# A change to a kernel

A Trainium2 kernel in raw Bass. Each change is traced through the code before it is run; then its result is given, and at the end why.

## The inputs

From the reference program:

~~~python
D_MODEL = 1024
BATCH = 1
SEQ = 1024
DEPTH = 2
DEC_BATCH = 1
DEC_SEQ = 32
PAST_LEN = 256
CHUNK = 64
N_MIXERS = 2
N_HEADS = 16
HEAD_DIM = D_MODEL // N_HEADS
PAST_CHUNKS = 8
REACH = PAST_CHUNKS * CHUNK
BAND = (PAST_CHUNKS + 1) * CHUNK
MAX_REL = 128
N_REL = 2 * MAX_REL + 1
MLP_BLOCK = 128
GMLP_WIDTH = D_MODEL
N_GROUPS = 16
GROUP_DIM = GMLP_WIDTH // N_GROUPS
D_FF = 2816
CONV_W = 3
N_A = (DEPTH + 1) // 2
N_B = DEPTH // 2
EPS = 1e-6
NEG = -1e30
kernel_name = "hybrid_chunk_band_attn_gmlp_convffn_step"
_drawn_inputs = setup_inputs
def setup_inputs(seed: int = 0) -> dict:
    key = jax.random.key(seed)
    ks = jax.random.split(key, 24)
    nrm = lambda k, shp, s: jax.random.normal(k, shp, jnp.float32) * s
    ca = min(REACH, PAST_LEN)
    return {
        "x_prompt": nrm(ks[0], (BATCH, SEQ, D_MODEL), 1.0),
        "x_sample": nrm(ks[1], (DEC_BATCH, DEC_SEQ, D_MODEL), 1.0),
        "cache_a_k": nrm(ks[2], (N_A, DEC_BATCH, ca, N_HEADS, HEAD_DIM), 1.0),
        "cache_a_v": nrm(ks[3], (N_A, DEC_BATCH, ca, N_HEADS, HEAD_DIM), 1.0),
        "state_ffn_conv": nrm(ks[4], (DEPTH, DEC_BATCH, CONV_W - 1, 2 * D_FF), 1.0),
        "ln_mix": 1.0 + nrm(ks[5], (DEPTH, D_MODEL), 0.05),
        "ln_ffn": 1.0 + nrm(ks[6], (DEPTH, D_MODEL), 0.05),
        "ln_final": 1.0 + nrm(ks[7], (D_MODEL,), 0.05),
        "a_w_qkv": nrm(ks[8], (N_A, D_MODEL, 3 * D_MODEL), D_MODEL ** -0.5),
        "a_rel_bias": nrm(ks[9], (N_A, N_HEADS, N_REL), 0.5),
        "a_w_o": nrm(ks[10], (N_A, D_MODEL, D_MODEL), D_MODEL ** -0.5),
        "b_w_in": nrm(ks[11], (N_B, D_MODEL, 2 * GMLP_WIDTH), D_MODEL ** -0.5),
        "b_v_norm": 1.0 + nrm(ks[12], (N_B, GMLP_WIDTH), 0.05),
        "b_w_s": nrm(ks[13], (N_B, N_GROUPS, MLP_BLOCK, MLP_BLOCK), MLP_BLOCK ** -0.5),
        "b_bias_s": 1.0 + nrm(ks[14], (N_B, N_GROUPS, MLP_BLOCK), 0.1),
        "b_w_out": nrm(ks[15], (N_B, GMLP_WIDTH, D_MODEL), GMLP_WIDTH ** -0.5),
        "f_w_up": nrm(ks[16], (DEPTH, D_MODEL, 2 * D_FF), D_MODEL ** -0.5),
        "f_conv_w": nrm(ks[17], (DEPTH, CONV_W, 2 * D_FF), CONV_W ** -0.5),
        "f_conv_b": nrm(ks[18], (DEPTH, 2 * D_FF), 0.02),
        "f_w_down": nrm(ks[19], (DEPTH, D_FF, D_MODEL), D_FF ** -0.5),
    }
def setup_inputs(seed=0):
    import zlib
    import numpy as np
    out = dict(_drawn_inputs(seed))
    spreads = {}
    factors = {'f_conv_b': 2.792}
    for name, (base, spread) in spreads.items():
        noise = np.random.default_rng([zlib.crc32(name.encode()), seed]).standard_normal(out[name].shape)
        drawn = base * np.exp(spread * noise) if base else spread * noise
        out[name] = __import__('jax').numpy.asarray(drawn.astype(out[name].dtype))
    for name, factor in factors.items():
        out[name] = (out[name] * factor).astype(out[name].dtype)
    return out
~~~

## The kernel

This version passes the check below. Parts that the changes do not touch are left out, as marked.

~~~python
from contextlib import ExitStack
import concourse.bass as bass
from concourse import mybir
F32 = mybir.dt.float32
F32R = mybir.dt.float32r
ALU = mybir.AluOpType
ACT = mybir.ActivationFunctionType
AX = mybir.AxisListType
P = 128
BANK = 512
EPS = 1e-6
NEG = -1e30
def build(nc, x_prompt, x_sample, cache_a_k, cache_a_v, state_ffn_conv, ln_mix, ln_ffn, ln_final,
# ... lines 14 to 17 left out
    SEQ, D = x_prompt.shape[1:]
    DEC = x_sample.shape[1]
    DEPTH = ln_mix.shape[0]
    HEADS, HD = cache_a_k.shape[3:]
    PAST = cache_a_k.shape[2]
# ... lines 23 to 27 left out
    KT = D // P
    GAP = 2
    TW = SEQ + DEC
    SMP = SEQ
    AW = TW + 2 * GAP
    CH = [(0, 352), (352, 352), (704, TW - 704)]
    NCH = len(CH)
    CONV_N = [352, 352, TW + GAP - 704]
    NB = SEQ // P
    BLOCKS = [(P * b, P) for b in range(NB)] + [(SMP, DEC)]
    CK = 64
    VAR = 3 * CK
    REV = 2 * P + CK
# ... lines 41 to 48 left out
    def sem(name):
        return ctx.enter_context(nc.semaphore(name))
    def hold(name, shape, dt=F32):
        return ctx.enter_context(nc.sbuf_tensor(name, shape, dt))
# ... lines 53 to 57 left out
    ones = hold("ones", [P, P])
    gains = hold("gains", [P, 5 * KT])
    taps = [hold(f"taps{i}", [P, 6, CT]) for i in range(DEPTH)]
    raw0 = hold("raw0", [P, 2048])
    w_hi = [hold(f"w_hi{i}", [P, 1024], F32R) for i in range(2)]
    w_lo = [hold(f"w_lo{i}", [P, 1024], F32R) for i in range(2)]
    psum = ctx.enter_context(nc.psum_tensor("psum", [P, 8, BANK], F32))
    squares = hold("squares", [P, 2, 352])
# ... lines 66 to 68 left out
    def region(*allocs):
        with ExitStack() as local:
            return [local.enter_context(nc.sbuf_tensor(*a)) for a in allocs]
    xin, par_rows = region(("xin", [P, NB + 1, D], F32), ("par_rows", [P, 7, P], F32))
# ... lines 73 to 99 left out
    bias_scratch = nc.dram_tensor("bias_scratch", [HEADS, CK, REV], F32, kind="Internal").ap()
    o_scratch = nc.dram_tensor("o_scratch", [2, PAIRS - 1, P, TW], F32R, kind="Internal").ap()
    def at_least(engine, semaphore, value):
        if not isinstance(value, int) or value > 0:
            engine.wait_ge(semaphore, value)
    passed = sem("passed")
    def stand(engine):
        engine.sem_inc(passed, 1)
# ... lines 108 to 114 left out
    def linear(pe, out, hi, lo, c, norm=None, tiles=range(KT), stop=True, gated=False):
        for k in tiles:
            if norm is not None:
                pe.wait_ge(Norm.lo, norm.tiles + KT * c + k + 1)
            if gated:
                pe.wait_ge(gs_lo, KT * c + k + 1)
            cut = slice(k * P, (k + 1) * P)
            last = product(pe, out, (hi[:, cut], lo[:, cut]), (chunk(gx_hi[:, k, :], c), chunk(gx_lo[:, k, :], c)),
                           k == 0, k == tiles[-1] and stop)
        return last
# ... lines 125 to 128 left out
    class Norm:
        def __init__(self, index, which, x_ready, split=True):
# ... lines 131 to 145 left out
        def act_tile(self, act, c, d):
# ... lines 147 to 151 left out
            act.activation(squares[:, k % 2, :CH[c][1]], chunk(x[:, d, :], c), ACT.Square).then_inc(self.squared, 1)
# ... lines 153 to 155 left out
        def dve_tile(self, dve, c, d):
            if self.split:
                dve.wait_ge(self.hi, self.tiles + KT * c + d + 1)
                dve.scalar_tensor_tensor(chunk(gx_lo[:, d, :], c), chunk(x[:, d, :], c), self.gain(d),
                                         chunk(gx_hi[:, d, :], c), ALU.mult, ALU.subtract).then_inc(self.lo, 1)
# ... lines 161 to 171 left out
        SPREAD = ((0, SEQ // 2, P, 6), (SEQ // 2, SEQ, P, 7), (SMP, TW, DEC, 6))
        def pe_columns(self, pe):
            pe.wait_ge(self.added, self.sums + KT * NCH)
            for b, (start, n) in enumerate(BLOCKS):
                mm = pe.matmul(psum[:n, 7, 2 * b:2 * b + 2], total[:, start:start + n], ones[:, 0:2],
                               start=True, stop=True)
            mm.then_inc(self.c_sum, 1)
        def dve_columns(self, dve):
            dve.wait_ge(self.c_sum, self.nth + 1)
            sums = psum[:, 7, :2 * (NB + 1)].rearrange("p (b i) -> p b i", i=2)
            for rows, cut in self.COLS:
                dve.tensor_scalar(rs_col[rows, cut], sums[rows, cut, 0], 1.0 / D, EPS, ALU.mult, ALU.add)\
                    .then_inc(self.c_mean, 1)
            for k, (rows, cut) in enumerate(self.COLS):
                dve.wait_ge(self.c_root, 2 * self.nth + k + 1)
                dve.reciprocal(rs_col[rows, cut], rs_col[rows, cut]).then_inc(self.c_inv, 1)
# ... lines 188 to 191 left out
        def act_roots(self, act):
            for k, (rows, cut) in enumerate(self.COLS):
                act.wait_ge(self.c_mean, 2 * self.nth + 2)
                act.activation(rs_col[rows, cut], rs_col[rows, cut], ACT.Sqrt).then_inc(self.c_root, 1)
        def pe_spread(self, pe, parts):
            for j in parts:
# ... lines 198 to 201 left out
                pe.matmul(psum[:, bank, :b - a], ones[:n, :], total[:n, a:b], start=True, stop=True)\
                    .then_inc(self.c_spread, 1)
        def act_spread(self, act, parts):
            for j in parts:
                a, b, n, bank = self.SPREAD[j]
                act.wait_ge(self.c_spread, 3 * self.nth + j + 1)
                act.activation(rstd[:, a:b], psum[:, bank, :b - a], ACT.Copy).then_inc(self.c_ready, 1)
        def rstd_wait(self, engine, c):
            parts = max(j for j, (a, b, _, _) in enumerate(self.SPREAD) if a < CH[c][0] + CH[c][1])
            engine.wait_ge(self.c_ready, 3 * self.nth + parts + 1)
# ... lines 212 to 220 left out
    NB_COLS = [[(slice(0, P), slice(0, NB_HALF))],
               [(slice(0, P), slice(NB_HALF, NB)), (slice(0, DEC), slice(NB, NB + 1))]]
    NB_AT = [0, 1, 3]
    def nb_columns(pe, g):
        pe.wait_ge(at_added, WO_DONE)
        pe.wait_ge(Norm.added, KT * (NCH - 1 + g))
        for b in NB_BLOCKS[g]:
            start, n = BLOCKS[b]
            mm = pe.matmul(psum[:n, 7, 2 * b:2 * b + 2], total[:, start:start + n], ones[:, 0:2], start=True, stop=True)
        mm.then_inc(nb_sum, 1)
    def nb_inverse(dve, g):
        dve.wait_ge(nb_sum, g + 1)
        sums = psum[:, 7, :2 * (NB + 1)].rearrange("p (b i) -> p b i", i=2)
        for rows, cut in NB_COLS[g]:
            dve.tensor_scalar(rs_col[rows, cut], sums[rows, cut, 0], 1.0 / D, EPS, ALU.mult, ALU.add)\
                .then_inc(nb_mean, 1)
        for k, (rows, cut) in enumerate(NB_COLS[g]):
            dve.wait_ge(nb_root, NB_AT[g] + k + 1)
            dve.reciprocal(rs_col[rows, cut], rs_col[rows, cut]).then_inc(nb_inv, 1)
# ... lines 240 to 244 left out
    def nb_roots(act, g):
        for k, (rows, cut) in enumerate(NB_COLS[g]):
            act.wait_ge(nb_mean, NB_AT[g + 1])
            act.activation(rs_col[rows, cut], rs_col[rows, cut], ACT.Sqrt).then_inc(nb_root, 1)
    def nb_spreads(pe, parts):
        for j in parts:
# ... lines 251 to 254 left out
            pe.matmul(psum[:, bank, :b - a], ones[:n, :], total[:n, a:b], start=True, stop=True).then_inc(nb_spread, 1)
    def nb_rstd(act, parts):
        for j in parts:
            a, b, n, bank = Norm.SPREAD[j]
            act.wait_ge(nb_spread, j + 1)
            act.activation(rstd[:, a:b], psum[:, bank, :b - a], ACT.Copy).then_inc(nb_ready, 1)
    x_in = [sem(f"x_in{b}") for b in range(NB + 1)]
    gains_in = sem("gains_in")
    par_in = sem("par_in")
    consts = sem("consts")
    eps_set = sem("eps_set")
    x_turned = sem("x_turned")
    x_act = sem("x_act")
    x_dve = sem("x_dve")
    par_turned = sem("par_turned")
    par_done = sem("par_done")
    LAST_BLOCK = [max(b for b in range(NB + 1) if BLOCKS[b][0] < CH[c][0] + CH[c][1]) for c in range(NCH)]
    FIRST = [(u, c) for c in range(NCH) for u in (0, 1)] + [(2, c) for c in range(NCH)]
    ACT_HALVES = 3
    def turned_by_dve(b):
        return b + 1 if b < ACT_HALVES else ACT_HALVES + 2 * (b - ACT_HALVES + 1)
    def x0_ready(engine, c, d):
        engine.wait_ge(x_act, min(LAST_BLOCK[c] + 1, ACT_HALVES))
        engine.wait_ge(x_dve, turned_by_dve(LAST_BLOCK[c]))
        if c == 0 and d == 0:
            engine.wait_ge(consts, 3)
            engine.wait_ge(par_done, 1)
    norm_a = Norm(0, 0, x0_ready)
# ... lines 283 to 289 left out
    FIRST_COLS = [[(slice(0, P), slice(0, 3))], [(slice(0, P), slice(3, 6))],
                  [(slice(0, P), slice(6, NB)), (slice(0, DEC), slice(NB, NB + 1))]]
    FIRST_AT = [0, 1, 2, 4]
    FIRST_CUT = [(0, 3 * P), (3 * P, 6 * P), (6 * P, TW)]
    def first_square(act, b):
        n = BLOCKS[b][1]
        act.wait_ge(x_in[b], 16)
        at_least(act, first_sq, b)
        junk = bias[:n, :, :, :].rearrange("p i h v -> p (i h v)")
        act.activation(junk, xin[:n, b, :], ACT.Square, accum_out=rs_col[:n, b:b + 1]).then_inc(first_sq, 1)
    def first_means(dve, g):
        dve.wait_ge(first_sq, min(3 * g + 3, NB + 1))
        for rows, cut in FIRST_COLS[g]:
            dve.tensor_scalar(rs_col[rows, cut], rs_col[rows, cut], 1.0 / D, EPS, ALU.mult, ALU.add)\
                .then_inc(first_mean, 1)
    def first_roots(act, g):
        for k, (rows, cut) in enumerate(FIRST_COLS[g]):
            act.wait_ge(first_mean, FIRST_AT[g] + k + 1)
            act.activation(rs_col[rows, cut], rs_col[rows, cut], ACT.Sqrt).then_inc(first_root, 1)
    def first_inverse(dve, g):
        for k, (rows, cut) in enumerate(FIRST_COLS[g]):
            dve.wait_ge(first_root, FIRST_AT[g] + k + 1)
            dve.reciprocal(rs_col[rows, cut], rs_col[rows, cut]).then_inc(first_inv, 1)
        dve.wait_ge(first_inv, FIRST_AT[g + 1])
        for b in range(3 * g, min(3 * g + 3, NB + 1)):
            start, n = BLOCKS[b]
            op = dve.tensor_scalar(total[:n, start:start + n], ident[:n, :n], rs_col[:n, b:b + 1], None, ALU.mult)
        op.then_inc(first_diag, 1)
    def first_spreads(pe, g):
        a, b = FIRST_CUT[g]
        pe.wait_ge(first_diag, g + 1)
        at_least(pe, first_ready, g)
        last = min(b, SEQ)
        mm = pe.matmul(psum[:, 4, :last - a], ones[:, :], total[:, a:last], start=True, stop=True)
        if b > SEQ:
            mm = pe.matmul(psum[:, 4, SEQ - a:b - a], ones[:DEC, :], total[:DEC, SEQ:b], start=True, stop=True)
        mm.then_inc(first_spread, 1)
    def first_rstd(act, g):
# ... lines 328 to 343 stand in the diff
            sp.dma_start(par_rows[:CT, 2 + 3 * i, :],
                         f_conv_w[i, 2].rearrange("(t p) -> t p", p=P)).then_inc(par_in, 16)
            sp.dma_start(par_rows[CT:2 * CT, 2 + 3 * i, :],
                         f_conv_b[i].rearrange("(t p) -> t p", p=P)).then_inc(par_in, 16)
            sp.dma_start(par_rows[:2 * CT, 3 + 3 * i, :],
                         state_ffn_conv[i, 0].rearrange("j (t p) -> (j t) p", p=P)).then_inc(par_in, 16)
        load_unit(sp, 0, 3, qkv_unit(0, 0))
        sp.wait_ge(rel_out, 16)
# ... lines 352 to 362 stand in the diff
        pool.memset(ident[:, :], 0.0).then_inc(consts, 1)
        pool.wait_ge(consts, 1)
        pool.affine_select(out=ident[:, :], in_=ident[:, :], compare_op=ALU.not_equal, fill=1.0, base=0,
# ... lines 366 to 374 stand in the diff
        pe.wait_ge(x_in[b], 16)
        for half in range(2):
            if half == 0:
                at_least(pe, x_act, min(b - 1, ACT_HALVES))
            if b >= 2 and (half == 1 or b - 2 >= ACT_HALVES):
                pe.wait_ge(x_dve, turned_by_dve(b - 2))
            for j in range(4):
                d = 4 * half + j
                last = pe.transpose(psum[:, half + 2 * (b % 2), j * P:j * P + n],
                                    xin[:n, b, d * P:(d + 1) * P], ident[:n, :n])
            last.then_inc(x_turned, 1)
    def turned(b, half):
        start, n = BLOCKS[b]
        src = psum[:, half + 2 * (b % 2), :].rearrange("p (j n) -> p j n", j=4)[:, :, :n]
        return x[:, 4 * half:4 * half + 4, start:start + n], src
    def turn_params(pe, i):
        pe.wait_ge(consts, 2)
        if i == 0:
            pe.wait_ge(gains_in, 16 * 3)
            pe.transpose(psum[:, 5, :5 * KT], par_rows[:5 * KT, 0, :], ident[:5 * KT, :5 * KT]).then_inc(par_turned, 1)
# ... lines 395 to 400 stand in the diff
        mm.then_inc(par_turned, 1)
    def copy_params(act, i):
        act.wait_ge(par_turned, i + 1)
        if i == 0:
            dst, src = gains[:, :], psum[:, 5, :5 * KT]
        else:
# ... lines 407 to 491 stand in the diff
    qkv_done = sem("qkv_done")
    lin_out = sem("lin_out")
    qk_done = sem("qk_done")
    biased = sem("biased")
    max_done = sem("max_done")
    exp_done = sem("exp_done")
    inv_done = sem("inv_done")
    p_done = sem("p_done")
    t_done = sem("t_done")
# ... lines 501 to 513 left out
    rel_in = sem("rel_in")
    rel_done = sem("rel_done")
# ... lines 516 to 521 left out
    STEPS = NB + 1
    BURST = NCH * KT
    HEAD_ROWS = [slice(0, CK), slice(CK, P)]
    LAST, LAST_PAR = PAIRS - 1, (PAIRS - 1) % 2
    ALL = STEPS * PAIRS
    def step_of(g):
        return divmod(g, STEPS)
# ... lines 529 to 536 left out
    T_PAIR = groups_to(STEPS)
    def turned_to(g):
        return T_PAIR * (g // STEPS) + groups_to(g % STEPS)
    TURN_BANK = [GROUP_BANK[i] for g in range(ALL) for i in range(len(key_groups(g % STEPS)))]
    def bank_free(n):
        return max([j for j in range(max(0, n - 4), n) if TURN_BANK[j] == TURN_BANK[n]], default=-1) + 1
    def window(s):
        return (P * key_blocks(s)[0], P * len(key_blocks(s))) if s < NB else (0, PAST + DEC)
    def rows_of(s):
        return P if s < NB else DEC
    def key_rows(s, kb):
        return P if s < NB or kb < 2 else DEC
# ... lines 549 to 552 left out
    B_PAIR = biases_to(STEPS)
# ... lines 554 to 560 left out
    def biased_to(g):
        return B_PAIR * (g // STEPS) + biases_to(g % STEPS)
# ... lines 563 to 565 left out
            return psum[:, 2 * h:2 * h + 2, :n // 2]
        return psum[:rows_of(s), 2 * h, :n]
    def both_scores(s):
        n = window(s)[1]
        if n > BANK:
            return psum[:, :4, :n // 2].rearrange("p (h i) n -> p h i n", h=2)
        return psum[:rows_of(s), 0:4:2, :n]
    def load_bias(sp, t, par):
        for h, half in enumerate(HEAD_ROWS):
            src = bass.AP(bias_scratch.tensor, 2 * CK * REV * t + P - 1, [[REV - 1, CK], [CK * REV, 2], [1, VAR]])
# ... lines 576 to 581 stand in the diff
        dve.tensor_tensor(w_lo[n % 2][:, :], raw0[:, 1024 * (n % 2):1024 * (n % 2) + 1024], w_hi[n % 2][:, :],
                          ALU.subtract).then_inc(at_lo, 1)
    WO = QKV0 + 3 * LAST
    WO_ROWS = KT
    RAW1_UNIT = WO + 2 * KT + 5
    LATE_SLOT = WO + 3 * KT - 1
    UNITS = WO + 3 * KT + 1
    def unit_slot(n):
        return n % 2 if n < LATE_SLOT else 2 + n - LATE_SLOT
    def unit_raw(n):
        raw = raw0 if n < RAW1_UNIT else raw1
        return raw[:, 1024 * (n % 2):1024 * (n % 2) + 1024]
    def unit_loaded(n):
        if n < RAW1_UNIT:
            return at_raw[n % 2], 16 * (n // 2 + 1)
        return at_raw1[n % 2], 16 * ((n - RAW1_UNIT) // 2 + 1)
    def unit_act(act, n):
        act.wait_ge(*unit_loaded(n))
        act.activation(f_hi[unit_slot(n)][:, :], unit_raw(n), ACT.Copy).then_inc(at_hi, 1)
    def unit_dve(dve, n):
        dve.wait_ge(at_hi, n + 1)
        dve.tensor_tensor(f_lo[unit_slot(n)][:, :], unit_raw(n), f_hi[unit_slot(n)][:, :],
                          ALU.subtract).then_inc(at_lo, 1)
    def unit_src(n):
        if n < WO:
            t, k = divmod(n - QKV0, 3)
            return qkv_unit(2 - k, t + 1)
# ... lines 609 to 613 left out
    def load_units(sp, units):
        for n in units:
            if n < RAW1_UNIT + 2:
                sp.wait_ge(at_lo, n - 1 if n < RAW1_UNIT else n - 3)
            if n == RAW1_UNIT:
                attention_read(sp)
            if n >= RAW1_UNIT + 2:
                sp.wait_ge(at_lo, n - 1)
            src, raw = unit_src(n), unit_raw(n)
            if src.shape[0] != P:
                src = src.rearrange("(k p) n -> p k n", p=P)
                raw = raw.rearrange("p (k n) -> p k n", k=KT)
            sp.dma_start(raw, src).then_inc(unit_loaded(n)[0], 16)
    def attention_read(engine):
        engine.wait_ge(o_out, ALL)
        engine.wait_ge(k_out, 32 * PAIRS)
        engine.wait_ge(v_out, 32 * PAIRS)
    def load_unit(sp, n_mod, count, src):
        at_least(sp, at_lo, count - 2)
        if not isinstance(count, int):
            stand(sp)
        raw = raw0[:, 1024 * n_mod:1024 * n_mod + 1024]
        if src.shape[0] != P:
            src = src.rearrange("(k p) n -> p k n", p=P)
            raw = raw.rearrange("p (k n) -> p k n", k=KT)
        sp.dma_start(raw, src).then_inc(at_raw[n_mod], 16)
    def qkv_unit(which, t):
        return a_w_qkv[0, :, bass.ds(D * which + P * t, P)]
    def attention_sp(sp):
        load_units(sp, [QKV0])
        for t in range(LAST):
            load_units(sp, [QKV0 + 3 * t + 1, QKV0 + 3 * t + 2])
            at_least(sp, biased, B_PAIR * t)
# ... lines 647 to 649 left out
    def attention_pool(pool):
        pool.wait_ge(first_sq, NB + 1)
        pool.wait_ge(x_act, ACT_HALVES)
        pool.wait_ge(x_dve, turned_by_dve(NB))
# ... lines 654 to 659 left out
        def cache(t, src, dst, done):
            flat = src[0, 0].rearrange("(b p) h e -> p b (h e)", p=P)
            pool.dma_start(dst[:, :, :], flat[:, :, P * t:P * (t + 1)]).then_inc(done, 16)
        def store_v(t):
            pool.dma_start(new_v_prompt[0, 0].rearrange("(b p) h e -> p b (h e)", p=P)[:, :, P * t:P * (t + 1)],
                           v_tok[t % 2][:, NB - 4:NB, :]).then_inc(v_out, 16)
            pool.dma_start(new_v_sample[0, 0].rearrange("p h e -> p (h e)")[:, P * t:P * (t + 1)],
                           v_tok[t % 2][:DEC, NB, :]).then_inc(v_out, 16)
        def store_k(t):
            pool.dma_start(new_k_prompt[0, 0].rearrange("(b p) h e -> p b (h e)", p=P)[:, :, P * t:P * (t + 1)],
                           kout[:, :4, :]).then_inc(k_out, 16)
            pool.dma_start(new_k_sample[0, 0].rearrange("p h e -> p (h e)")[:, P * t:P * (t + 1)],
                           kout[:DEC, 4, :]).then_inc(k_out, 16)
        def spill(t, i):
            a, b = O_PIECE[i]
            pool.wait_ge(o_out, STEPS * t + 3 * (i + 1))
            for part, o in enumerate((o_hi, o_lo)):
                pool.dma_start(o_scratch[part, t, :, a:b], o[:, a:b]).then_inc(spilled[i], 16)
        def back(c):
            pool.wait_ge(qkv_done, STEPS * LAST + 6 + c + 1)
            for i in (0, 1, 2):
                if O_PIECE[i][0] < CH[c][0] + CH[c][1] and CH[c][0] < O_PIECE[i][1]:
                    pool.wait_ge(spilled[i], 32 * LAST)
            for part, gx in enumerate((gx_hi, gx_lo)):
                pool.dma_start(chunk(gx[:, :LAST, :], c), chunk(o_scratch[part].rearrange("t p n -> p t n"), c))\
# ... lines 685 to 691 left out
        for t in range(PAIRS):
            g = STEPS * t
# ... lines 694 to 707 left out
            pool.wait_ge(kv_copied, extras_to(g + STEPS))
# ... lines 709 to 712 left out
    def extra_pe(pe, e, par_next, bank):
        out = psum[:, bank, :]
        for j, b in enumerate(e[1:] if e[0] != "kc" else (0, 1)):
            if e[0] == "kc":
                last = pe.transpose(out[:, P * j:P * (j + 1)], kc[:, b, :], ident[:, :])
            else:
                start, n = BLOCKS[b]
                src = stage if e[0] == "v" else kT[par_next]
                last = pe.transpose(out[:n, P * j:P * (j + 1)], src[:, start:start + n], ident[:, :])
        last.then_inc(kv_turned, 1)
    def extra_act(act, e, par_next, bank):
        out = psum[:, bank, :]
        if e[0] == "kc":
            dst, src = kcT[:, :], out[:, :PAST]
        else:
            first, n, m = e[1], BLOCKS[e[1]][1], len(e) - 1
# ... lines 729 to 739 stand in the diff
        at_least(pe, kv_copied, n - 1)
        extra_pe(pe, FIRST_EXTRAS[n], 0, 4 + n % 2)
    QUERY_CHUNK = {0: 0, 2: 1, 5: 2}
    assert all(P * (s + 1) <= CH[max(c for r, c in QUERY_CHUNK.items() if r <= s)][0] + 352 for s in range(NB))
    O_PIECE = [(0, 3 * P), (3 * P, 6 * P), (6 * P, TW)]
    SHORT = KT // 2
    C0_DONE = KT + SHORT
    WO_DONE = C0_DONE + 2 * KT
    def o_place(t):
        return (o_hi[:, :], o_lo[:, :]) if t < LAST else (gx_hi[:, LAST, :], gx_lo[:, LAST, :])
# ... lines 750 to 753 left out
    def wo_free(i):
        return KT if i == 0 else C0_DONE + i - 1
    def attention_pe(pe):
        for o in range(5, STEPS - 1):
            first_pe(pe, o)
            if o in (5, 6):
                turn_params(pe, o - 4)
            if o == 6:
                pe.wait_ge(par_done, 1 + DEPTH)
                pe.wait_ge(lin_out, 5)
                for n in range(3):
                    first_extra(pe, n)
        for n in (3, 4):
            first_extra(pe, n)
        def scores(g):
            t, s = step_of(g)
            par = t % 2
            at_least(pe, exp_done, 2 * g)
            first, n = window(s)
            if s == NB:
                pe.wait_ge(kv_copied, extras_to(STEPS * t + 3))
                for h in range(2):
                    pe.matmul(psum[:, 2 * h, :PAST], q_tok[par][HEAD_ROWS[h], SMP:], kcT[HEAD_ROWS[h], :],
                              start=True, stop=True)
# ... lines 778 to 781 left out
            if s in QUERY_CHUNK:
                pe.wait_ge(lin_out, STEPS * t + 2 * NCH + QUERY_CHUNK[s] + 1)
# ... lines 784 to 791 left out
        def turn(g, groups):
            t, s = step_of(g)
            for i in groups:
# ... lines 795 to 797 left out
                at_least(pe, t_copied, bank_free(n))
                for j, kb in enumerate(key_groups(s)[i]):
                    rows = key_rows(s, kb)
                    at = P * (kb - key_blocks(s)[0])
                    for h in range(2):
                        mm = pe.transpose(psum[:rows, GROUP_BANK[i], P * (2 * j + h):P * (2 * j + h + 1)],
                                          probs[g % 2][h][:, at:at + rows], ident[:, :])
                mm.then_inc(t_done, 1)
        def weigh(g):
# ... lines 807 to 809 left out
            at_least(pe, o_out, g)
# ... lines 811 to 813 left out
            for i, group in enumerate(key_groups(s)):
                for j, kb in enumerate(group):
                    rows = key_rows(s, kb)
                    for h in range(2):
                        if s == NB and kb < 2:
                            v = vc[:, kb, HEAD_ROWS[h]]
                        else:
                            v = v_tok[t % 2][:rows, kb if s < NB else NB, HEAD_ROWS[h]]
                        mm = pe.matmul(psum[HEAD_ROWS[h], 6, :m], v, pT[:rows, i, P * (2 * j + h):P * (2 * j + h) + m],
# ... lines 823 to 825 left out
        def projection(t, s):
            u, c = divmod(s, NCH)
            n = QKV0 + 3 * t + u
            pe.wait_ge(lin_out, STEPS * (t + 1) + s)
            pe.wait_ge(at_lo, n + 1)
            linear(pe, psum[:, 7, :CH[c][1]], w_hi[n % 2], w_lo[n % 2], c).then_inc(qkv_done, 1)
        def filler(d):
            n = WO + d
            if d == 0:
                pe.wait_ge(lin_out, STEPS * PAIRS)
                pe.wait_ge(o_back[0], 32)
            at_least(pe, at_added, d)
            pe.wait_ge(at_lo, n + 1)
            if d >= SHORT:
                pe.wait_ge(o_out, STEPS * LAST + 3)
            linear(pe, psum[:, 7, :CH[0][1]], w_hi[n % 2], w_lo[n % 2], 0, None,
                   range(LAST if d < SHORT else KT)).then_inc(wo_done, 1)
        def short(d):
            n = WO + WO_ROWS
            if d == 0:
                pe.wait_ge(exp_done, 2 * ALL)
                pe.wait_ge(at_lo, n + 1)
            cut = slice(P * d, P * (d + 1))
            product(pe, psum[:, d, :CH[0][1]], (w_hi[n % 2][:, cut], w_lo[n % 2][:, cut]),
                    (chunk(gx_hi[:, LAST, :], 0), chunk(gx_lo[:, LAST, :], 0)), True, True).then_inc(wo_done, 1)
        for g in range(ALL + 2):
            t, s = step_of(g)
            third = [2] if 1 <= g <= ALL and len(key_groups((g - 1) % STEPS)) > 2 else []
# ... lines 854 to 860 left out
            if 1 <= g <= ALL:
                turn(g - 1, range(min(2, len(key_groups((g - 1) % STEPS)))))
# ... lines 863 to 865 left out
            if g == 0:
                first_pe(pe, STEPS - 1)
            elif g <= STEPS * LAST:
                projection(*step_of(g - 1))
            elif t == LAST:
                filler(s - 1)
            turn(g - 1, third)
            if g < ALL and extra_at(g):
                at_least(pe, o_out, g - 1)
# ... lines 875 to 878 left out
        for i in range(2 * KT):
# ... lines 880 to 886 left out
            pe.wait_ge(at_lo, n + 1)
            out, hi, lo = psum[:, 7 - i % 2, :CH[c][1]], f_hi[unit_slot(n)], f_lo[unit_slot(n)]
            linear(pe, out, hi, lo, c, None, range(LAST), False)
            if i == 0:
                pe.wait_ge(o_out, STEPS * LAST + LAST_BLOCK[c] + 1)
            linear(pe, out, hi, lo, c, None, range(LAST, KT)).then_inc(wo_done, 1)
    def attention_act(act, norm):
        act.wait_ge(qkv_done, 5)
        split_act(act, 2)
# ... lines 896 to 898 left out
        split_act(act, 3)
# ... lines 900 to 902 left out
        def copy(g, groups):
            s = g % STEPS
            m = rows_of(s)
            for i in groups:
                group = key_groups(s)[i]
                rows = key_rows(s, group[0])
                act.wait_ge(t_done, turned_to(g) + i + 1)
                dst, src = (v[:rows].rearrange("p (i n) -> p i n", n=P)[:, :2 * len(group), :m]
                            for v in (pT[:, i, :], psum[:, GROUP_BANK[i], :]))
                act.activation(dst, src, ACT.Copy).then_inc(t_copied, 1)
        def exps(g):
            s = g % STEPS
# ... lines 915 to 922 left out
        def high(g):
# ... lines 924 to 928 left out
            act.activation(o_place(t)[0][:, start:start + n], psum[:, 6, :n], ACT.Copy).then_inc(o_hi_done, 1)
        for g in range(ALL + 2):
            t, s = step_of(g)
            third = [2] if 1 <= g <= ALL and len(key_groups((g - 1) % STEPS)) > 2 else []
            if g >= 2:
                high(g - 2)
            if 1 <= g <= ALL:
                copy(g - 1, range(min(2, len(key_groups((g - 1) % STEPS)))))
            if g < ALL:
                exps(g)
            if 1 <= g <= STEPS * LAST and s % 3 == 1:
                act.wait_ge(qkv_done, STEPS * (t + 1) + s - 1)
                unit_act(act, QKV0 + 3 * t + 1 + s // 3)
            elif t == LAST and s == 1:
                act.wait_ge(qkv_done, STEPS * PAIRS)
                unit_act(act, WO + 1)
            elif t == LAST and s > 1:
                act.wait_ge(wo_done, s - 1)
                unit_act(act, WO + s)
            elif g == ALL:
# ... lines 949 to 952 left out
            if g < ALL and extra_at(g):
                act.wait_ge(kv_turned, extras_to(g) + 1)
                if s == 3:
                    at_least(act, v_out, 32 * t)
                elif s == 7:
                    act.wait_ge(k_out, 32 * (t + 1))
                extra_act(act, extra_at(g), (t + 1) % 2, 6)
        for i in range(2 * KT):
# ... lines 961 to 967 left out
            elif i == KT:
                act.wait_ge(wo_done, C0_DONE + KT)
            norm.act_tile(act, *divmod(i, KT))
            if i == 2 * KT - 2:
                ffn[0].split(act, None, 0, 0)
        act.wait_ge(wo_done, WO_DONE)
        ffn[0].split(act, None, 0, 1)
        for d in range(KT):
            norm.act_tile(act, NCH - 1, d)
            if d == 4:
                nb_roots(act, 0)
# ... lines 979 to 985 stand in the diff
        if u < 2:
            dst = chunk((stage, kT[par])[u], c)
            dve.tensor_tensor(dst, src, r, ALU.mult).then_inc(lin_out, 1)
# ... lines 989 to 995 stand in the diff
            if o == 4:
                split_dve(dve, 2)
        dve.wait_ge(bias_zero, 2)
        dve.wait_ge(q_zero, 2)
        def maxima(g):
            t, s = step_of(g)
            par = t % 2
            n = window(s)[1]
            dve.wait_ge(qk_done, 2 * (g + 1))
            if s == 0:
                dve.wait_ge(bias_in, 32 * (t + 1))
            if s == NB:
                part, b = psum[:DEC, 0:4:2, PAST - P:n], bias[:DEC, par, :, 0:P + DEC]
            elif n > BANK:
                part, b = psum[:, 1:4:2, n // 2 - 2 * P:n // 2], bias[:, par, :, :]
            else:
                m = min(n, 2 * P)
                part, b = psum[:, 0:4:2, n - m:n], bias[:, par, :, 2 * P - m:]
            dve.tensor_tensor(part, part, b, ALU.add).then_inc(biased, 1)
# ... lines 1015 to 1019 left out
        def low(g):
# ... lines 1021 to 1024 left out
            dve.tensor_tensor(lo[:, start:start + n], psum[:, 6, :n], hi[:, start:start + n],
                              ALU.subtract).then_inc(o_out, 1)
        def scale(g):
            s = g % STEPS
# ... lines 1029 to 1035 left out
        def add(n, c, d, bank):
            dve.wait_ge(wo_done, n + 1)
            at_least(dve, at_added, n - KT if n >= KT else 0)
            dve.tensor_tensor(chunk(x[:, d, :], c), chunk(x[:, d, :], c), psum[:, bank, :CH[c][1]], ALU.add)\
                .then_inc(at_added, 1)
        for g in range(ALL + 2):
# ... lines 1042 to 1046 left out
            if 1 <= g <= STEPS * LAST and s % 3 == 1:
                unit_dve(dve, QKV0 + 3 * t + 1 + s // 3)
            elif t == LAST and s:
                unit_dve(dve, WO + s)
            elif g == ALL:
# ... lines 1052 to 1054 left out
            if g == 0:
                first_out(dve, STEPS - 1)
            elif g <= STEPS * LAST:
                dve.wait_ge(qkv_done, STEPS + g)
                of, k = step_of(g - 1)
                qkv_out(dve, *divmod(k, NCH), 7, (of + 1) % 2)
            elif t == LAST:
                add(s - 1, 0, s - 1, 7)
            elif g == ALL:
# ... lines 1064 to 1083 left out
    class Ffn:
# ... lines 1085 to 1087 left out
        w_hi = sem("ffn_w_hi")
        w_lo = sem("ffn_w_lo")
# ... lines 1090 to 1120 left out
        def sp_first(self, sp):
            sp.dma_start(raw0[:, :].rearrange("p (k n) -> p k n", k=KT), self.up_src(0, 0)).then_inc(self.gate_in, 16)
        def sp(self, sp, region_free, next_load):
            region_free(sp)
            sp.dma_start(raw1[:, :].rearrange("p (k n) -> p k n", k=KT), self.up_src(1, 0)).then_inc(self.value_in, 16)
            def iteration(it, last):
                done = self.done + it
                sp.wait_ge(self.w_lo, WEIGHTS * done + 3)
                stand(sp)
                sp.dma_start(raw0[:, :].rearrange("p (i n) -> p i n", i=2), self.down_src(it)).then_inc(self.down_in, 16)
                if not last:
                    sp.wait_ge(self.w_lo, WEIGHTS * done + 4)
# ... lines 1133 to 1135 left out
                    sp.wait_ge(self.w_lo, WEIGHTS * done + 6)
                    stand(sp)
                    sp.dma_start(raw0[:, :].rearrange("p (k n) -> p k n", k=KT), self.up_src(0, it + 1))\
# ... lines 1139 to 1155 left out
        def split(self, act, dve, it, u):
# ... lines 1157 to 1159 left out
            if act is not None:
# ... lines 1161 to 1168 left out
                act.activation(shape(f_hi[slot]), self.raw_of(u), ACT.Copy).then_inc(self.w_hi, 1)
            else:
                dve.wait_ge(self.w_hi, count)
                dve.tensor_tensor(shape(f_lo[slot]), self.raw_of(u), shape(f_hi[slot]), ALU.subtract)\
                    .then_inc(self.w_lo, 1)
# ... lines 1174 to 1191 left out
        def pe(self, pe, banks_free, beside=lambda e, n: None):
            ring = RING
            def iteration(it, first, last):
                done = self.done + it
                for o, (u, c) in enumerate(self.items(first)):
# ... lines 1197 to 1211 left out
                    if c == 0:
                        pe.wait_ge(self.w_lo, WEIGHTS * done + u + 1)
# ... lines 1214 to 1221 left out
                for n in range(DOWN):
# ... lines 1223 to 1227 left out
                    if n == 0:
                        pe.wait_ge(self.w_lo, WEIGHTS * done + 6)
# ... lines 1230 to 1249 left out
        def act(self, act, next_split, beside=lambda e, n: None):
            def value_hi(done, u, c):
# ... lines 1252 to 1254 left out
                act.activation(h_hi[i][:, start:start + n], prod[:, k_par(c, i), :n], ACT.Copy).then_inc(self.h_hi, 1)
# ... lines 1256 to 1316 left out
        def dve(self, dve, next_split, beside=lambda e, n: None):
            def value_lo(done, u, c):
# ... lines 1319 to 1321 left out
                dve.tensor_tensor(h_lo[i][:, start:start + n], prod[:, k_par(c, i), :n], h_hi[i][:, start:start + n],
                                  ALU.subtract).then_inc(self.h_lo, 1)
# ... lines 1324 to 1461 left out
    HALF = CK
    def raw_unit(u):
        return raw0[:, :].rearrange("p (k i n) -> p k i n", k=KT, i=2)[:, :, u, :]
    def g_split(act, dve, i, u):
        if act is not None:
            act.wait_ge(g_raw, 16 * (i + 1))
            act.activation(w_hi[u][:, :].rearrange("p (k n) -> p k n", k=KT), raw_unit(u), ACT.Copy).then_inc(g_hi, 1)
        else:
            dve.wait_ge(g_hi, 2 * i + u + 1)
            dve.tensor_tensor(w_lo[u][:, :].rearrange("p (k n) -> p k n", k=KT), raw_unit(u),
                              w_hi[u][:, :].rearrange("p (k n) -> p k n", k=KT), ALU.subtract).then_inc(g_lo, 1)
# ... lines 1473 to 1481 left out
    def g_sp(sp, region_free):
# ... lines 1483 to 1488 left out
        for h in range(2):
            src = bass.AP(b_bias_s.tensor, h * P, [[0, HALF], [2 * P, KT], [1, P]])
            sp.dma_start(bs[HALF * h:HALF * (h + 1), :, :], src).then_inc(bs_in, 16)
# ... lines 1492 to 1500 left out
        sp.dma_start(new_gmlp_v[0, 0], v_n[:DEC, NB % 2, :]).then_inc(gv_out, 16)
# ... lines 1502 to 1505 left out
    def g_sp_first(sp):
        sp.wait_ge(ffn[0].w_lo, WEIGHTS * FIT)
# ... lines 1508 to 1529 left out
        def outputs(i, wait, norm=None, gated_tiles=False):
# ... lines 1531 to 1609 left out
    def g_act(act, norm, norm_out):
        def v_set(i, first):
            for o in range(OUT6):
# ... lines 1613 to 1624 left out
                src = gm_t[:, o % 2, :n] if isinstance(i, int) else gm_t[:, o % 2:o % 2 + 1, :n]
                act.activation(dst, src, ACT.Gelu).then_inc(gelu_done, 1)
# ... lines 1627 to 1635 left out
        def copy_ws(groups):
            for j in groups:
                act.wait_ge(ws_turned, j + 1)
                act.activation(wsT[:, 4 * j:4 * j + 4, :].rearrange("p g n -> p (g n)"), psum[:, 6 + j % 2, :],
                               ACT.Copy).then_inc(ws_copied, 1)
# ... lines 1641 to 1646 left out
        for group in range(2):
            act.wait_ge(v_mean, V_AT[group + 1])
            for rows, cut in V_COLS[group]:
                act.activation(rc_v[rows, cut], rc_v[rows, cut], ACT.Sqrt).then_inc(v_root, 1)
# ... lines 1651 to 1655 left out
        def gated_hi(c, tiles):
            for d in tiles:
# ... lines 1658 to 1662 left out
                act.activation(chunk(gx_hi[:, d, :], c), chunk(vT[:, d, :], c), ACT.Copy).then_inc(gs_hi, 1)
# ... lines 1664 to 1702 left out
    def g_dve(dve, norm, norm_out):
# ... lines 1704 to 1722 left out
        def v_inverse(group):
# ... lines 1724 to 1728 left out
            for k, (rows, cut) in enumerate(V_COLS[group]):
                dve.wait_ge(v_root, V_AT[group] + k + 1)
                dve.reciprocal(rc_v[rows, cut], rc_v[rows, cut]).then_inc(v_rstd, 1)
# ... lines 1732 to 1743 left out
        def mix(b):
            start, n = BLOCKS[b]
            dve.wait_ge(mix_done, 2 * (b + 1))
            for bank in range(2):
                src = psum[:, 4 + 2 * (b % 2) + bank, :].rearrange("p (k n) -> p k n", n=P)[:, :, :n]
# ... lines 1749 to 1759 left out
        def gated_lo(c, tiles):
            for d in tiles:
                dve.wait_ge(gs_hi, KT * c + d + 1)
                dve.tensor_tensor(chunk(gx_lo[:, d, :], c), chunk(vT[:, d, :], c), chunk(gx_hi[:, d, :], c),
                                  ALU.subtract).then_inc(gs_lo, 1)
# ... lines 1765 to 1792 left out
    def g_pool(pool, norm, norm_out, region_free):
# ... lines 1794 to 1816 left out
        with pool.Fori(SETS, 2 * SETS) as i:
            for o in range(OUT6):
# ... lines 1819 to 1821 left out
                pool.tensor_tensor(tile, tile, gm_t[:, o % 2:o % 2 + 1, :CH[c][1]], ALU.mult).then_inc(gated, 1)
# ... lines 1823 to 1849 left out
        before = DOWN * (DEPTH * FIT - 1)
# ... lines 1851 to 1915 left out
    def final_sp_first(sp):
        sp.wait_ge(ffn[1].w_lo, WEIGHTS * (2 * FIT - 1) + 4)
# ... lines 1918 to 1920 left out
    def attention_over(engine):
        engine.wait_ge(at_added, WO_DONE)
        attention_read(engine)
    def unit_buffers_over(engine):
        engine.wait_ge(at_lo, UNITS)
# ... lines 1926 to 1930 left out
    def ffn0_over(engine):
        engine.wait_ge(ffn[0].added, DOWN * FIT)
        engine.wait_ge(ffn[0].tails_out, 32)
    def gmlp_over(engine):
        engine.wait_ge(gs_lo, NCH * KT)
        engine.wait_ge(gv_out, 16)
# ... lines 1937 to 1942 left out
    block = ctx.enter_context(nc.Block())
    @block.sync
    def _(sp):
        input_sp(sp)
        attention_sp(sp)
        sp.wait_ge(at_lo, RAW1_UNIT)
# ... lines 1949 to 2021 left out
~~~

## The check

Each version is built for the chip and then run in the instruction-level simulator with its race detector on. The run must end, and the outputs must be finite and agree with the reference within bounds. A version can fail by a data race, a semaphore race, a deadlock, NaN or inf, wrong values, a read of memory that it has not written, or a refusal by the build. The simulator fills memory that was never written with NaN and refuses most reads of bytes that still belong to an earlier tile. The race detector takes semaphore waits and drains, with what follows from them, as order. Queue order serves between TensorE's matmuls and transposes, except in the row-tile case below; on another engine it does not order a compute instruction's write after an earlier compute instruction's read, whatever the distance. It also counts as data races, when nothing orders them, two engines on one PSUM bank and 32-partition quadrant, reads included; two matmuls from different row tiles of one tiling mode into one bank and quadrant; and two Pool instructions in which different Q7 cores both read or both write the same 16 partitions, the cores being counted from each operand's start partition. A wait on an engine's compute instruction covers its earlier compute instructions. Most reads of SBUF or PSUM bytes last written under another tensor's name are refused, padding included.

## Change 1, to the kernel above

~~~diff
--- before.py
+++ after.py
@@ -328,16 +328,21 @@
         a, b = FIRST_CUT[g]
         act.wait_ge(first_spread, g + 1)
         act.activation(rstd[:, a:b], psum[:, 4, :b - a], ACT.Copy).then_inc(first_ready, 1)
+    def load_half(engine, n, part):
+        rows = slice(part * KT // 2, (part + 1) * KT // 2)
+        raw = raw0[:, 1024 * n:1024 * (n + 1)].rearrange("p (k n) -> p k n", k=KT)[:, rows, :]
+        src = qkv_unit(2 - n, 0).rearrange("(k p) n -> p k n", p=P)[:, rows, :]
+        engine.dma_start(raw, src).then_inc((at_raw[n], half_in[n])[part], 16)
     def input_sp(sp):
         def block(b):
             sp.dma_start(xin[:, b, :], x_prompt[0, P * b:P * (b + 1), :]).then_inc(x_in[b], 16)
         block(0)
+        load_half(sp, 0, 0)
         block(2)
-        load_unit(sp, 0, 1, qkv_unit(2, 0))
-        block(4)
-        load_unit(sp, 1, 2, qkv_unit(1, 0))
-        block(6)
-        sp.dma_start(xin[:DEC, NB, :], x_sample[0]).then_inc(x_in[NB], 16)
+        block(3)
+        load_half(sp, 1, 0)
+        block(5)
+        block(7)
         for i in range(DEPTH):
             sp.dma_start(par_rows[:2 * CT, 1 + 3 * i, :],
                          f_conv_w[i, 0:2].rearrange("j (t p) -> (j t) p", p=P)).then_inc(par_in, 16)
@@ -352,11 +357,17 @@
         sp.wait_ge(first_sq, NB + 1)
         load_bias(sp, 0, 0)
     def input_act_dma(act):
+        def block(b):
+            act.dma_start(xin[:, b, :], x_prompt[0, P * b:P * (b + 1), :]).then_inc(x_in[b], 16)
+        block(1)
+        load_half(act, 0, 1)
         act.dma_start(par_rows[:2 * KT, 0, :], ln_mix.rearrange("l (t p) -> (l t) p", p=P)).then_inc(gains_in, 16)
         act.dma_start(par_rows[2 * KT:4 * KT, 0, :], ln_ffn.rearrange("l (t p) -> (l t) p", p=P)).then_inc(gains_in, 16)
         act.dma_start(par_rows[4 * KT:5 * KT, 0, :], ln_final.rearrange("(t p) -> t p", p=P)).then_inc(gains_in, 16)
-        for b in range(1, NB, 2):
-            act.dma_start(xin[:, b, :], x_prompt[0, P * b:P * (b + 1), :]).then_inc(x_in[b], 16)
+        block(4)
+        load_half(act, 1, 1)
+        block(6)
+        act.dma_start(xin[:DEC, NB, :], x_sample[0]).then_inc(x_in[NB], 16)
     def input_pool(pool):
         pool.dma_start(rel_tab[:, :], a_rel_bias[0]).then_inc(rel_in, 16)
         pool.memset(rel_rev[:, 0:P], 0.0).then_inc(rel_done, 1)
@@ -366,9 +377,12 @@
                            pattern=[[-1, P]], channel_multiplier=1).then_inc(consts, 1)
         pool.memset(ones[:, :], 1.0).then_inc(consts, 1)
         pool.memset(eps_col[:, :], EPS).then_inc(eps_set, 1)
+        pool.wait_ge(at_lo, 1)
+        pool.wait_ge(at_hi, 2)
+        pool.tensor_tensor(w_lo[1][:, :], raw0[:, 1024:2048], w_hi[1][:, :], ALU.subtract).then_inc(at_lo, 1)
         pool.wait_ge(rel_done, 2)
-        pool.wait_ge(x_in[NB - 2], 16)
         pool.wait_ge(x_in[NB - 1], 16)
+        pool.wait_ge(x_in[NB], 16)
         pool.dma_start(bias_scratch, rel_rev[:, None, :].to_broadcast([HEADS, CK, REV])).then_inc(rel_out, 16)
     def turn_block(pe, b):
         n = BLOCKS[b][1]
@@ -395,6 +409,7 @@
             return
         pe.wait_ge(par_in, 16 * 4 * DEPTH)
         pe.wait_ge(par_done, i)
+        pe.wait_ge(lin_out, 3)
         n = 2 * CT
         for j in range(3):
             mm = pe.transpose(psum[:, 5, n * j:n * (j + 1)], par_rows[:n, 3 * (i - 1) + 1 + j, :], ident[:n, :n])
@@ -407,85 +422,97 @@
             dst, src = taps[i - 1][:, :, :].rearrange("p j t -> p (j t)"), psum[:, 5, :6 * CT]
         act.activation(dst, src, ACT.Copy).then_inc(par_done, 1)
     def input_pe(pe):
+        pe.wait_ge(consts, 2)
+        for b in range(3):
+            turn_block(pe, b)
         turn_params(pe, 0)
-        for b in range(5):
-            turn_block(pe, b)
+        turn_block(pe, 3)
         first_pe(pe, 0)
+        turn_block(pe, 4)
+        turn_block(pe, 5)
         first_pe(pe, 1)
         first_spreads(pe, 0)
-        for b in (5, 6):
-            turn_block(pe, b)
+        turn_block(pe, 6)
         first_pe(pe, 2)
+        turn_block(pe, 7)
+        turn_block(pe, 8)
+        first_pe(pe, 3)
         first_spreads(pe, 1)
-        first_pe(pe, 3)
-        for b in (7, 8):
-            turn_block(pe, b)
         first_pe(pe, 4)
         first_spreads(pe, 2)
     def input_act(act):
+        def block_copy(b):
+            act.wait_ge(x_turned, 2 * b + 1)
+            act.activation(*turned(b, 0), ACT.Copy).then_inc(x_act, 1)
         def block(b):
             first_square(act, b)
-            if b < ACT_HALVES:
-                act.wait_ge(x_turned, 2 * b + 1)
-                act.activation(*turned(b, 0), ACT.Copy).then_inc(x_act, 1)
-        def halves(c):
-            for d in range(KT):
+            block_copy(b)
+        def halves(c, tiles=range(KT)):
+            for d in tiles:
                 norm_a.x_ready(act, c, d)
                 norm_a.act_hi(act, c, d)
+        act.wait_ge(consts, 3)
+        act.activation(squares[:, 0, :1], ones[:, :1], ACT.Sqrt)
+        block(0)
+        split_act(act, 0)
+        block_copy(1)
+        block_copy(2)
         copy_params(act, 0)
-        for b in range(3):
-            block(b)
-        split_act(act, 0)
         halves(0)
         split_act(act, 1)
+        first_square(act, 1)
+        first_square(act, 2)
         first_roots(act, 0)
-        block(3)
+        first_square(act, 3)
+        halves(1, range(4))
         first_rstd(act, 0)
-        block(4)
-        block(5)
-        halves(1)
+        halves(1, range(4, KT))
+        for b in range(4, 6):
+            first_square(act, b)
         first_roots(act, 1)
-        block(6)
+        for b in range(6, NB + 1):
+            first_square(act, b)
+        halves(2, range(4))
         first_rstd(act, 1)
-        block(7)
-        block(8)
-        halves(2)
         first_roots(act, 2)
+        halves(2, range(4, KT))
         first_rstd(act, 2)
     def input_dve(dve):
         def block(b):
             for half in range(0 if b >= ACT_HALVES else 1, 2):
                 dve.wait_ge(x_turned, 2 * b + half + 1)
                 dve.tensor_copy(*turned(b, half)).then_inc(x_dve, 1)
-        def halves(c):
-            for d in range(KT):
+        def halves(c, tiles=range(KT)):
+            for d in tiles:
                 norm_a.dve_tile(dve, c, d)
-        dve.wait_ge(rel_in, 16)
-        dve.tensor_scalar(rel_rev[:, P:], rel_tab[:, 2 * P - 1::-1][:, :REV - P], rel_tab[:, 2 * P:], None,
-                          ALU.subtract).then_inc(rel_done, 1)
         for b in range(3):
             block(b)
         split_dve(dve, 0)
         halves(0)
+        dve.wait_ge(rel_in, 16)
+        dve.tensor_scalar(rel_rev[:, P:], rel_tab[:, 2 * P - 1::-1][:, :REV - P], rel_tab[:, 2 * P:], None,
+                          ALU.subtract).then_inc(rel_done, 1)
+        block(3)
+        block(4)
         first_means(dve, 0)
-        split_dve(dve, 1)
-        block(3)
+        block(5)
         first_inverse(dve, 0)
-        block(4)
+        halves(1)
         first_out(dve, 0)
-        block(5)
         first_out(dve, 1)
+        block(6)
         first_means(dve, 1)
-        halves(1)
+        block(7)
         first_inverse(dve, 1)
-        block(6)
-        block(7)
+        block(8)
+        halves(2, range(2))
+        first_means(dve, 2)
+        halves(2, range(2, KT))
+        first_inverse(dve, 2)
         first_out(dve, 2)
-        block(8)
-        first_means(dve, 2)
-        halves(2)
-        first_inverse(dve, 2)
+        first_out(dve, 3)
     QKV0 = 3
+    half_in = [sem(f"half_in{i}") for i in range(2)]
     at_raw = [sem(f"at_raw{i}") for i in range(2)]
     at_hi = sem("at_hi")
     at_lo = sem("at_lo")
@@ -576,6 +603,8 @@
             sp.dma_start(bias[half, par, :, CK * h:CK * h + VAR], src).then_inc(bias_in, 16)
     def split_act(act, n):
         act.wait_ge(at_raw[n % 2], 16 * (n // 2 + 1))
+        if n < 2:
+            act.wait_ge(half_in[n], 16)
         act.activation(w_hi[n % 2][:, :], raw0[:, 1024 * (n % 2):1024 * (n % 2) + 1024], ACT.Copy).then_inc(at_hi, 1)
     def split_dve(dve, n):
         dve.wait_ge(at_hi, n + 1)
@@ -729,11 +758,18 @@
             src = out[:n, :P * m].rearrange("p (b n) -> p b n", n=P)
             dst = v_tok[par_next][:n, first:first + m, :] if e[0] == "v" else kout[:n, first - 4:first - 4 + m, :]
         act.activation(dst, src, ACT.Copy).then_inc(kv_copied, 1)
+    def first_bank(o):
+        return (6, 7, 5, 6, 7, 2, 3, 6, 7)[o]
     def first_pe(pe, o):
         u, c = FIRST[o]
-        at_least(pe, lin_out, o - 1)
+        if o == 2:
+            pe.wait_ge(par_done, 1)
+        elif o in (5, 6):
+            pe.wait_ge(x_dve, turned_by_dve(NB - 1))
+        else:
+            at_least(pe, lin_out, (0, 0, None, 1, 2, None, None, 4, 5)[o])
         pe.wait_ge(at_lo, u + 1)
-        linear(pe, psum[:, 6 + o % 2, :CH[c][1]], w_hi[u % 2], w_lo[u % 2], c, norm_a if u == 0 else None)\
+        linear(pe, psum[:, first_bank(o), :CH[c][1]], w_hi[u % 2], w_lo[u % 2], c, norm_a if u == 0 else None)\
             .then_inc(qkv_done, 1)
     FIRST_EXTRAS = [EXTRAS[s] for s in (3, 4, 5, 7, 8)]
     def first_extra(pe, n):
@@ -979,7 +1015,7 @@
     def first_out(dve, o):
         dve.wait_ge(first_ready, FIRST[o][1] + 1)
         dve.wait_ge(qkv_done, o + 1)
-        qkv_out(dve, *FIRST[o], 6 + o % 2, 0)
+        qkv_out(dve, *FIRST[o], first_bank(o), 0)
     def qkv_out(dve, u, c, bank, par):
         start, n = CH[c]
         src, r = psum[:, bank, :n], rstd[:, start:start + n]
@@ -989,7 +1025,7 @@
         else:
             dve.scalar_tensor_tensor(chunk(q_tok[par], c), src, SCALE, r, ALU.mult, ALU.mult).then_inc(lin_out, 1)
     def attention_dve(dve, norm):
-        for o in range(3, STEPS - 1):
+        for o in range(4, STEPS - 1):
             if o == 6:
                 split_dve(dve, 3)
             first_out(dve, o)
~~~

### Trace

1. Hunks in order.
 - `load_half` is new: half of a unit into `raw0`, incrementing `at_raw[n]` or `half_in[n]`. `input_sp` and `input_act_dma` share out the x blocks and halves anew.
 - `input_pool`: a Pool `tensor_tensor` writes `w_lo[1]` and increments `at_lo`. The `x_in` waits become 7 and 8.
 - `turn_params`: adds `lin_out >= 3` for i > 0.
 - `input_pe`, `input_act`, `input_dve`: reordered. A Sqrt on `squares[:, 0, :1]` is added, and `split_dve(dve, 1)` is gone.
 - `split_act`: waits `half_in[n]` when n < 2.
 - `first_bank`: banks (6,7,5,6,7,2,3,6,7) replace `6 + o % 2`, with new waits in `first_pe`. `attention_dve` starts at 4.

2. Loads. x blocks 0,2,3,5,7 come from SP and 1,4,6 plus the sample from ACT; each of the nine `x_in` gets one 16. `load_half` rows are 0:4 and 4:8 of an 8x128 view, shapes [128,4,128] on both sides, and `qkv_unit(2 - n, 0)` gives which=2 and 1, as before. Can `split_act` pass with half a unit? Part 0 raises `at_raw[n]` to 16, part 1 raises `half_in[n]` to 16, and both are waited for. The next load into slot 0, `load_unit(sp, 0, 3, ...)`, waits `at_lo >= 1`, which follows both halves and both readers, and brings `at_raw[0]` to 32, which is what `16 * (2 // 2 + 1)` asks. Slot 1 is reloaded for n=3 by `load_units` after `at_lo >= 2`. Closed.

3. `at_lo` now has two incrementing engines. Could Pool meet a wait meant for DVE? Pool itself does `pool.wait_ge(at_lo, 1)`, so value 1 is always DVE's `split_dve(0)` and 2 is Pool's. Value 3 is `split_dve(2)`, which waits `at_hi >= 3`; `split_act(2)` stands after `act.wait_ge(qkv_done, 5)`, and `first_pe(1)` waited `at_lo >= 2` (u=1). So Pool's increment precedes DVE's third. The Pool operands: `at_hi >= 2` comes after ACT saw both halves of slot 1 and wrote `w_hi[1]`. All are SBUF, 128 partitions starting at 0, so the Q7 cores keep to their own rows and no PSUM is touched. `w_lo[1]` is next written by `split_dve(3)` after `at_hi >= 4`; lines 896-902 are partly left out, but slot 1's n=3 load needs `at_lo >= 2`, so that write follows Pool's. The readers of `w_lo[1]` are o=1,3,5; the left-out lines of `attention_act` guard o=5 as they must guard `w_hi[1]`, and the u/o pairing is unchanged.

4. ACT's Sqrt reads `ones` after `consts >= 3`, and writes `squares[:, 0, :1]` without an increment. The next writer is ACT's `act_tile` much later, after waits on PE work that rests on later ACT increments, which cover it. `squares` is a `hold`, so no name changes under it.

5. Identity: `turn_block` now comes before `turn_params(pe, 0)`, which carried `consts >= 2`. The line `pe.wait_ge(consts, 2)` at the head of `input_pe` replaces it.

6. Transpose banks. Block b uses banks 0,1 (even) or 2,3 (odd). b=2: `x_act >= 1`, `x_dve >= 1`. b=4: `x_act >= 3`, `x_dve >= 3`. b=5: `x_dve >= 5`, both halves of block 3. b=8: `x_dve >= 11`, block 6. Each covers the previous reader of its bank.

7. Projection banks.
 - Bank 6: o=0,3,7. o=3 waits `lin_out >= 1`, o=7 waits 4: the previous occupant read.
 - Bank 7: o=1,4,8 with waits 0,2,5. Correct.
 - Bank 5: o=2 waits `par_done >= 1`, the ACT copy of gains. `turn_params(pe, 1)` then waits `lin_out >= 3`, which is `first_out(2)`.
 - Banks 2 and 3: o=5,6 wait `x_dve >= turned_by_dve(7)` = 13, both halves of block 7, the last in those banks. ACT's last read of bank 2 was block 1, behind block 3's wait.
 DVE uses `first_bank(o)` in `first_out`, including o=8 at g=0.

8. Are banks 2, 3, 6, 7 free for attention? `scores(0)` has s=0 in `QUERY_CHUNK`, so it waits `lin_out >= 7`, which covers o=5 and o=6 (banks 2,3), and block 8's DVE copies as earlier DVE work. `weigh(0)` in bank 6 needs probabilities that DVE makes after `first_out(7)`. `projection(0, 0)` in bank 7 waits `lin_out >= 9`, after o=8. The first turn groups run at g=1 while o=8 may be in bank 7, but at g=2 they stand in the same relation to `projection(0, 0)` in bank 7. `GROUP_BANK` itself is left out. `first_extra` in banks 4,5 follows `par_done >= 3`, after `first_rstd(2)` and both tap copies, and `lin_out >= 5`.

9. Does the new order deadlock? Start: PE turns 0,1,2; of ACT, turn 2 needs only `block_copy(0)`, and of DVE the copy of block 0, and ACT's `split_act(0)` before `block_copy(1)` needs DMAs only. DVE copies 0-2 and splits. ACT `halves(0)` needs `x_act` 3, `x_dve` 3, `consts` 3, `par_done` 1, all earlier. PE turn 5 needs `x_dve` 5, DVE's block 3 after `halves(0)`. `first_pe(1)` needs Pool's split, after ACT's `split_act(1)`; Pool has nothing blocking before it.

10. Middle. DVE `first_means(0)` needs `first_sq` 3, given before ACT `first_roots(0)`. ACT `halves(1)` needs `x_dve` 9: DVE's block 5 follows `first_means(0)`, and PE turn 5 precedes `first_pe(1)`. ACT's `first_rstd(0)` needs `first_spread` 1, after DVE `first_inverse(0)`, which stands before DVE `halves(1)`. PE turn 6 needs 7; `first_pe(2)` needs DVE `halves(1)`; turn 8 needs 11, block 6, after `first_out(0)` and `first_out(1)`, whose `first_ready` 1 and `qkv_done` 2 are met.

11. Last. DVE `first_means(1)` needs `first_sq` 6, ACT's squares 4,5 before `first_roots(1)`. DVE block 8 gives `x_dve` 15, which ACT `halves(2, range(4))` wants. DVE does two tiles, then `first_means(2)` with `first_sq` 9 already issued by ACT. ACT `first_rstd(1)` needs PE `first_spreads(1)` after `first_pe(3)`, whose `lin_out >= 1` is met. `first_roots(2)` gets `first_mean` 4 because DVE's two tiles used only tiles 0,1. DVE's tiles 4-7 follow ACT's, then `first_inverse(2)`, PE `first_pe(4)` (`lin_out >= 2`), `first_spreads(2)`. `first_out(2)` and `first_out(3)` need `first_ready` 2 and `qkv_done` 3, 4. Attention: o=6 needs `at_lo` 3, from DVE after `first_out(4)`. No cycle.

12. Order of counts: Norm tiles are still issued c by c, d by d on ACT and DVE, so `KT * c + d + 1` holds. `rs_col` columns written by later squares (3 on) are disjoint from group 0's columns. `rel_rev[:, P:]` is written by DVE before `rel_done` 2, and Pool's DMA waits for it; the altered `x_in` waits guard no bytes of that DMA.

13. Weighing: no fault was found. The riskiest new access is Pool's write of `w_lo[1]` sharing `at_lo`, closed by `pool.wait_ge(at_lo, 1)` with `pool.wait_ge(at_hi, 2)`; next are banks 2,3 for o=5,6, closed by the `x_dve` wait and by `lin_out >= 7` in `scores`. The left-out `GROUP_BANK` and waits of `attention_act` leave a small doubt. The forecast is that the version passes.

Verdict before the run: it passes the check (chance of passing: 88 in 100).

### Result

The version failed with a data race.

~~~text
RaceCondition: Single-core race (core 0)
READ(kT0) without proper synchronization with prior op WRITE(kT0) which is DVE instruction #65, but this READ is only synchronized with DVE instructions through #64.
Prior Instruction I-13284 : DVE TensorTensor wait:S[qkv_done]>=6 out=[dt.float32@kT0_set+704:[[1056, 128], [1, 352]]] in=[dt.float32@psum_set+1024:[[4096, 128], [1, 352]], dt.float32@rstd_set+704:[[1056, 128], [1, 352]]] op=AluOpType.mult  update:S[lin_out]++1
Current Instruction I-4232 :  PE Matmult out=[dt.float32@psum_set+2688:[[4096, 128], [1, 128]]] in=[dt.float32@ident_set:[[128, 128], [1, 128]], dt.float32@kT0_set+640:[[1056, 128], [1, 128]]] start_tensor_calc=True stop_tensor_calc=True is_transpose=True tile_size=(128, 128) tile_position=(0, 0) 
~~~

## Trying a fix

PE's transpose of `kT0` columns 640 to 767 is ordered only through DVE instruction 64; instruction 65, the write from column 704, waits `qkv_done>=6`. That is `first_out(5)`, since `FIRST[5]` is (1, 2), and it brings `lin_out` to 6. The reader puts 128 columns at offset 128 of bank 5: likely `first_extra(pe, 3)`, block 5. Before the change `first_pe(pe, 7)` waited `o - 1` = 6 and covered it. The new tuple gives o=7 only 4, enough for bank 6; the wait of 5 covers `stage` alone. The repair must order both late extras after `lin_out` 6. A wait before their loop does so and keeps the relaxed bank waits; it also covers n=4, likely block 8. `scores(0)` already waits 7.

~~~diff
--- before.py
+++ after.py
@@ -800,4 +800,5 @@
                 for n in range(3):
                     first_extra(pe, n)
+        pe.wait_ge(lin_out, 6)
         for n in (3, 4):
             first_extra(pe, n)
~~~

The sixth `lin_out` increment is `first_out(5)`, the last write of `kT0` in this phase, so both extras read finished columns. No cycle appears: `first_out(5)` needs only `first_ready` 3 and `qkv_done` 6, both given before the new wait, and stands before `split_dve(dve, 3)`. What remains is a second fault hidden behind this one, in the left-out `GROUP_BANK` or the bank swap of o=7 and o=8; that is the smaller likelihood. Chance of passing: 88 in 100.

The patched version passed the check.

The pass confirms that ordering both extras after `lin_out` 6 ends the race, and the check finds no second fault; the patched version was not run on a chip. The patch cures the fault and keeps the rest of the change as it is. Raising o=7's 4 to 6 in `first_pe` is another place. "covers `stage` alone" is false: 5 also covers o = 1 and 3, the first two chunks of `kT0`. Column 640 makes the block 5, and bank 5 makes the reader n = 1 or 3; the pass, with the wait placed after n = 2, leaves 3. Only block 8 for n = 4 still rests on the left-out `EXTRAS`.

## Why change 1 failed

A wait that keeps a PSUM bank can also be the one that orders a read of SBUF data, and lowering it to what the bank needs can drop the order of that read. Here `at_least(pe, lin_out, o - 1)` had guarded the `kT0` data along with the bank. By the Trainium skill's architecture overview, engines run in parallel and synchronize only through semaphores. A chip could therefore read columns of `kT0` before DVE has written them, if DVE lagged. Whether it would on real timing is not run.

The trace in hindsight. Step 8 went wrong. It closed `first_extra` as "in banks 4,5" behind `par_done >= 3` and `lin_out >= 5`. The first, with the `kv_copied` wait in `first_extra`, covers where the transposes write; the second is too low for the source of the late extras, `src = stage if e[0] == "v" else kT[par_next]`, whose last chunk was not checked. Step 7 holds for the banks, but it judged the lowered `lin_out` waits only by the bank's previous occupant. The forecast of step 13 fell with step 8.

The printed code showed the gap. `FIRST` places (1, 2) at o = 5, the loop `for o in range(5, STEPS - 1)` ends at o = 7, and no wait on `lin_out` that PE meets before `for n in (3, 4)` asks for more than 5. The patched version puts a wait there.

Step 8 also left the first turn groups against o = 8 in bank 7 on a comparison with a later trip, which is no proof; the message does not concern it, and the patched version passed with those lines unchanged. The counts of steps 6, 7, 10 and 11 (5, 11, 13; 9, 7; 15) recount correctly.

To carry over. When a change lowers or removes a semaphore wait, list the later instructions on that engine that use memory which the counted instructions write or read, and check that each is still ordered after the ones it depends on.
